# A change to a kernel

A Trainium2 kernel in raw Bass. Each change is traced through the code before it is run; then its result is given, and at the end why.

## The inputs

From the reference program:

~~~python
D_MODEL = 1024
BATCH = 1
SEQ = 256
DEPTH = 2
N_MEM = 256
D_FF = 2816
EPS = 1e-6
GLA_HEADS = 4
GLA_DK = D_MODEL // 2 // GLA_HEADS
GLA_DV = D_MODEL // GLA_HEADS
GLA_GATE_RANK = 16
GLA_GATE_TAU = 16.0
GLA_CHUNK = 64
MLA_HEADS = 8
MLA_Q_RANK = 384
MLA_KV_RANK = 256
MLA_NOPE = 128
MLA_ROPE = 64
MLA_DV = 128
ROPE_BASE = 10000.0
Q_BLOCK = 128
MEM_HEADS = 4
MEM_DH = 128
MEM_Q_WIDTH = MEM_HEADS * MEM_DH
MIX_WIDTH = D_MODEL + MEM_Q_WIDTH
GLA_WIDTHS = (GLA_HEADS * GLA_DK, GLA_HEADS * GLA_DK, GLA_HEADS * GLA_DV,
              GLA_GATE_RANK, GLA_HEADS * GLA_DV, MEM_Q_WIDTH)
GLA_IN = sum(GLA_WIDTHS)
GLA_SPLITS = tuple(int(c) for c in np.cumsum(GLA_WIDTHS)[:-1])
MLA_WIDTHS = (MLA_Q_RANK, MLA_KV_RANK, MLA_ROPE, MEM_Q_WIDTH)
MLA_IN = sum(MLA_WIDTHS)
MLA_SPLITS = tuple(int(c) for c in np.cumsum(MLA_WIDTHS)[:-1])
N_GLA = (DEPTH + 1) // 2
N_MLA = DEPTH // 2
HEAD_DIM = 64
N_TOK_HEADS = 12
N_KV_HEADS = 3
GQA_GROUP = N_TOK_HEADS // N_KV_HEADS
def setup_inputs(seed=0):
    out = dict(first_inputs(seed))
    for name, value in second_inputs(seed + 1).items():
        if name != "x":
            out[name + "_2"] = value
    return out
def setup_inputs(seed=0):
    import zlib
    import numpy as np
    out = dict(_drawn_inputs(seed))
    spreads = {}
    factors = {'ffn1_norm': 2.892,
     'ffn2_norm': 3.92,
     'mem_norm': 8.0,
     'memq_norm': 8.0,
     'memk_norm': 8.0,
     'gla_out_norm': 4.428,
     'mla_q_norm': 8.0,
     'mla_kv_norm': 7.179,
     'mla_qn_norm': 8.0,
     'mla_qr_norm': 8.0,
     'mla_kn_norm': 8.0,
     'mla_kr_norm': 8.0,
     'mem_norm_g_2': 6.487,
     'g_mix_post_2': 20.883,
     'attn_sink_2': 64.0,
     'qk_norm_g_2': 38.906,
     'g_ffn_pre_2': 10.334,
     'g_ffn_post_2': 22.27}
    for name, (base, spread) in spreads.items():
        noise = np.random.default_rng([zlib.crc32(name.encode()), seed]).standard_normal(out[name].shape)
        drawn = base * np.exp(spread * noise) if base else spread * noise
        out[name] = __import__('jax').numpy.asarray(drawn.astype(out[name].dtype))
    for name, factor in factors.items():
        out[name] = (out[name] * factor).astype(out[name].dtype)
    return out
~~~

## The kernel

This version passes the check below. Parts that the changes do not touch are left out, as marked.

~~~python
from contextlib import ExitStack
import numpy as np
import concourse.bass as bass
from concourse import mybir
ALU = mybir.AluOpType
ACT = mybir.ActivationFunctionType
F32 = mybir.dt.float32
F32R = mybir.dt.float32r
U32 = mybir.dt.uint32
AX_X = mybir.AxisListType.X
P = 128
S = 256
TT = S // P
D = 1024
KD = D // P
# ... lines 16 to 19 left out
NB = 4
RAW, RING, LEAD = 3, 6, 3
GH, GDK, GDV, GC, GTAU, GRANK = 4, 128, 256, 64, 16.0, 16
MH, NOPE, ROPE, MDV, QR, KVR = 8, 128, 64, 128, 384, 256
XH, XD = 4, 128
CW = QR + KVR + ROPE
QH, KH, HD = 12, 3, 64
# ... lines 27 to 32 stand in the diff
    return np.cos(ang), np.sin(ang)
# ... lines 34 to 41 left out
    cc, sc = rotation(pos % 64, HD // 2, 10000.0)
# ... lines 43 to 88 left out
    at, col, index = {}, 0, {"act": 0, "dve": 0}
# ... lines 90 to 94 left out
STAT, STAT_W = statistics()
# ... lines 96 to 116 left out
        self.w, self.units, self.turn = w, [], {}
    def rows(self, m, per=1):
        k, c = m.shape
        tiles = m.reshape(k // P, P, c)
# ... lines 121 to 125 left out
    def columns(self, m):
        u = np.zeros((P, KD, P), np.float32)
        u[:, :, :m.shape[1]] = m.reshape(KD, P, -1).transpose(1, 0, 2)
        self.units.append(u.reshape(P, UNIT))
    def norm(self, *_):
        pass
# ... lines 132 to 184 left out
def build(nc, units, x_in, mem_in, mem2_in, const_in, gain_in, row_in, alpha_in, post_in, out):
    NU = units.shape[0]
    with ExitStack() as ctx:
        def sb(name, shape, dt=F32):
            return ctx.enter_context(nc.sbuf_tensor(name, shape, dt))
        def sem(name):
            return ctx.enter_context(nc.semaphore(name))
        ps = ctx.enter_context(nc.psum_tensor("ps", [P, 8, 512], F32))
        ps_y = ps[:, 0:4, :].rearrange("p (t j) c -> p t (j c)", t=TT)
# ... lines 194 to 197 left out
        rows = sb("rows", [P, TT, D])
        junk = sb("junk", [P, D])
        act_hi = sb("act_hi", [P, 12, S], F32R)
        act_lo = sb("act_lo", [P, 12, S], F32R)
        sil = sb("sil", [P, 2, S])
        hid = sb("hid", [P, 2, S])
# ... lines 204 to 206 left out
        prob = sb("prob", [P, NB, TT, S])
        probT = sb("probT", [P, 2, TT, S])
        kmT = sb("kmT", [P, 4, S])
        vm = sb("vm", [P, TT, 512])
# ... lines 211 to 216 stand in the diff
        row = sb("row", [P, ROW_W])
        alpha = sb("alpha", [GRANK, 512])
        lowT = sb("lowT", [GRANK, S])
        decay = sb("decay", [P, 4 * GH])
        sums = sb("sums", [P, STAT_W])
# ... lines 222 to 227 stand in the diff
        es = sb("es", [P, NB, TT])
# ... lines 229 to 231 left out
        ident = c_("ident")
        def a_(at, n):
            return arena[:, at:at + n]
        def stat(name, t=rstd):
            _, _, _, col, cols, _ = STAT[name]
            return t[:, col:col + cols]
        raw_landed = [sem(f"raw_landed{n}") for n in range(RAW)]
        x_landed = sem("x_landed")
# ... lines 240 to 244 left out
        unit_used = sem("unit_used")
        ss_act = sem("ss_act")
        ss_dve = sem("ss_dve")
        mean_ready = sem("mean_ready")
        rstd_ready = sem("rstd_ready")
        half_ready = sem("half_ready")
        rows_ready = sem("rows_ready")
        turned = sem("turned")
        turn_hi = sem("turn_hi")
        turn_taken = sem("turn_taken")
# ... lines 255 to 260 stand in the diff
        hid_lo_ready = sem("hid_lo_ready")
# ... lines 262 to 275 left out
        junked = sem("junked")
        out_landed = sem("out_landed")
        block = ctx.enter_context(nc.Block())
        G_Q, G_K, G_A, G_B, G_C, G_QI, G_KJ, G_QX, G_KD, G_V = (1024 * n for n in range(10))
        G_KDT, G_S, G_STATE, G_R = 0, 1024, 2048, 5120
        M_QN, M_QR, M_KN, M_KR, M_C, M_Q = 0, 2048, 3072, 5120, 5376, 6784
        B_P, B_QT, B_KD, B_KT = 0, 2816, 4352, 5120
# ... lines 283 to 285 left out
        g_v, g_r = arena3(G_V, TT, 1024), arena3(G_R, TT, 1024)
# ... lines 287 to 289 left out
        m_c = arena3(M_C, TT, CW)
        m_q = arena3(M_Q, TT, MH * (NOPE + ROPE))
        m_kv = arena3(M_Q, TT, MH * (NOPE + MDV))
        m_qnT, m_qrT, m_knT, m_krT = (arena3(M_QN, MH, S), arena3(M_QR, MH // 2, S), arena3(M_KN, MH, S),
                                      a_(M_KR, S))
        b_p, b_qT, b_kT = arena3(B_P, TT, INW), arena3(B_QT, QH // 2, S), arena3(B_KT, KH, S)
# ... lines 296 to 335 left out
        def turn_tiles(src, n, width=P):
            return [[src[:, t, k * width:(k + 1) * width] for t in range(TT)] for k in range(n)]
        @block.sync
        def _(sp):
# ... lines 340 to 344 left out
            for u in range(RING):
                if u >= RAW:
                    sp.wait_ge(lo_ready, u - RAW + 1)
                load(u, u % RAW)
            loops = NU // RING - 1
            with sp.Fori(1, loops + 1) as i:
                for k in range(RING):
                    sp.wait_ge(lo_ready, i * RING + (k - RAW + 1))
                    sp.dma_start(raw[:, k % RAW, :],
                                 units[bass.ds(i * RING + k, 1)].rearrange("o p c -> p (o c)")
                                 ).then_inc(raw_landed[k % RAW], 16)
# ... lines 356 to 363 stand in the diff
            class Stages:
                posts = xs = 0
                def stats(self, *names):
                    for name in names:
                        n, index, who, col, cols, mean = STAT[name]
                        pool.wait_ge(ss_act if who == "act" else ss_dve, index)
                        nc.gpsimd.tensor_scalar(means[:, col:col + cols], sums[:, col:col + cols], 1.0 / mean, EPS,
                                                ALU.mult, ALU.add).then_inc(mean_ready, 1)
                        pool.wait_ge(mean_ready, n)
                        nc.gpsimd.tensor_tensor(rstd[:, col:col + cols], means[:, col:col + cols],
                                                minus_half[:, 0:cols], ALU.pow).then_inc(rstd_ready, 1)
                def load_memory(self, src):
                    pool.dma_start(mem_rows, src).then_inc(mem_landed, 16)
                def norm_beside_memory(self, name, _g, _k, m):
                    self.stats(name)
                def norm(self, name, *_):
# ... lines 380 to 385 stand in the diff
                def end(self, end):
                    if end.startswith(("post", "fpost")):
                        pool.wait_ge(x_ready, self.xs)
                        pool.dma_start(gpost[:], post_in[self.posts:self.posts + 1, :].partition_broadcast(P)
# ... lines 390 to 396 stand in the diff
                    self.stats("memk1", "cq", "ckv", "kr", "qn", "qr", "kn")
# ... lines 398 to 401 left out
                def out(self, _n, end):
                    self.end(end)
                def gqa(self, b):
# ... lines 405 to 413 stand in the diff
            act.dma_start(row[:], row_in.partition_broadcast(P)).then_inc(params_landed, 16)
            act.dma_start(alpha[:], alpha_in).then_inc(params_landed, 16)
# ... lines 416 to 423 stand in the diff
                    act.wait_ge(act_step, self.steps)
                def projected(self, n):
                    self.used += n
                    act.wait_ge(unit_used, self.used)
                def split(self, n):
                    for _ in range(n):
                        u = self.u
                        if u >= NU:
                            return
                        act.wait_ge(raw_landed[u % RAW], 16 * (u // RAW + 1))
                        if u >= RING:
                            act.wait_ge(unit_used, u - RING + 1)
                        nc.scalar.activation(whi[:, u % RING, :], raw[:, u % RAW, :], ACT.Copy).then_inc(hi_ready, 1)
                        self.u += 1
# ... lines 438 to 446 left out
                def squares(self, name, src):
                    for t, s_ in enumerate(src):
                        n, col = STAT[name][1], STAT[name][3]
                        self.square(s_, sums[:, col + t:col + t + 1], t == len(src) - 1)
                def square(self, src, total_, last):
                    if self.junked:
                        act.wait_ge(junked, self.junked)
                    ins = nc.scalar.activation(junk[:, 0:src.shape[-1]], src, ACT.Square, accum_out=total_)
                    ins.then_inc(junked, 1)
                    self.junked += 1
# ... lines 457 to 477 stand in the diff
                    self.squares(name, [x[:, t, :] for t in range(TT)])
                    self.split(4)
# ... lines 480 to 500 left out
                        self.take_hi(range(at, at + 4), 4)
# ... lines 502 to 518 stand in the diff
                    def two_chunks(i, left=RING):
                        for cc in range(2):
                            for k3 in range(3):
                                if 3 * cc + k3 >= left:
                                    continue
                                u = u0 + 3 * cc + k3
                                act.wait_ge(raw_landed[u % RAW], i * (16 * RING // RAW) + 16 * (u // RAW + 1))
# ... lines 526 to 532 stand in the diff
                    for i in range(loops, (CH - 2) // 2):
                        two_chunks(i, NU - u0 - i * RING)
# ... lines 535 to 540 left out
                    self.end(end)
# ... lines 542 to 549 stand in the diff
                    self.end(end)
                def gla(self):
                    self.split(9)
                    self.projected(9)
                    nc.scalar.activation(a_(G_Q, 1024), ps[:, 0:2, :].rearrange("p a b -> p (a b)"), ACT.Copy,
                                         scale=GDK ** -0.5).then_inc(evac_act, 1)
# ... lines 556 to 563 left out
                    for dst, src, sc in ((G_QI, G_A, 1), (G_KJ, G_A, -1), (G_QX, G_B, 1), (G_KD, G_C, 1)):
                        nc.scalar.activation(a_(dst, 1024), a_(src, 1024), ACT.Exp,
                                             scale=sc / GTAU).then_inc(gla_act, 1)
                    self.projected(8)
# ... lines 568 to 575 stand in the diff
                    for t in range(TT):
# ... lines 577 to 581 left out
                    self.take_hi([at + k % 2 for k in range(KD)], 0)
# ... lines 583 to 613 stand in the diff
                    n, base = len(jobs), self.jobs
                    for s in range(n + 5):
                        if 1 <= s <= n:
                            j, job = s - 1, jobs[s - 1]
                            act.wait_ge(top_ready, base + j + 1)
# ... lines 619 to 642 left out
        def _(dve):
            V = nc.vector
            class Stages:
                u = used = g = th = ea = xs = gu = jobs = rr = steps = posts = 0
                def step(self, ins):
                    ins.then_inc(dve_step, 1)
                    self.steps += 1
                    dve.wait_ge(dve_step, self.steps)
# ... lines 651 to 653 left out
                def split(self, n):
                    for _ in range(n):
                        u = self.u
                        if u >= NU:
                            return
                        dve.wait_ge(hi_ready, u + 1)
                        V.tensor_tensor(wlo[:, u % RING, :], raw[:, u % RAW, :], whi[:, u % RING, :].bitcast(F32),
                                        ALU.subtract).then_inc(lo_ready, 1)
                        self.u += 1
# ... lines 663 to 674 left out
                def take(self, dsts):
                    for pair in pairs(dsts):
                        self.g += 1
                        dve.wait_ge(turned, self.g)
                        for n, (d, col) in enumerate(pair):
                            src = ps[:, 6 + (self.g - 1) % 2, n * S:(n + 1) * S]
                            if col is None:
                                ins = V.tensor_copy(d, src)
                            else:
                                ins = V.tensor_scalar(d, src, gain[:, col:col + 1], None, ALU.mult)
                        ins.then_inc(turn_taken, 1)
                def scaled(self, name, src):
                    n, _, _, col, _, _ = STAT[name]
                    dve.wait_ge(rstd_ready, n)
# ... lines 689 to 703 stand in the diff
                    n, _, _, col, cols, _ = STAT[name]
# ... lines 705 to 745 left out
                def ffn(self, name, g, k, end, m=None):
# ... lines 747 to 768 stand in the diff
                    u0 = self.u
                    def two_chunks(i, left=RING):
                        for cc in range(2):
                            for k3 in range(3):
                                u = u0 + 3 * cc + k3
                                if 3 * cc + k3 < left:
                                    dve.wait_ge(hi_ready, i * RING + (u + 1))
                                    V.tensor_tensor(wlo[:, u % RING, :], raw[:, u % RAW, :],
                                                    whi[:, u % RING, :].bitcast(F32),
# ... lines 778 to 783 stand in the diff
                        two_chunks(i)
# ... lines 785 to 794 left out
                def end(self, end):
                    dve.wait_ge(unit_used, self.used)
                    if self.xs == 0:
# ... lines 798 to 824 stand in the diff
                    self.end(end)
                def gla(self):
# ... lines 827 to 829 left out
                    V.tensor_copy(lowT[:], ps[0:GRANK, 4, 0:S]).then_inc(gla_dve, 1)
                    V.tensor_copy(a_(G_K, 1024), ps[:, 2:4, :].rearrange("p a b -> p (a b)")).then_inc(evac_dve, 1)
# ... lines 832 to 873 left out
                    for n in range(3):
                        dve.wait_ge(gla_pe, 3 + n)
                        for h in range(GH):
                            if n == 0:
                                ins = V.tensor_copy(g_state[:, h, 0, :], u4[:, h, :])
                            else:
                                ins = V.scalar_tensor_tensor(out=g_state[:, h, n, :], in0=g_state[:, h, n - 1, :],
                                                             scalar=decay[:, 4 * h + n:4 * h + n + 1],
# ... lines 882 to 889 stand in the diff
                    for t in range(TT):
# ... lines 891 to 904 left out
                def rotate(self, v, heads, half, cos, sin):
# ... lines 906 to 912 left out
                    self.step(V.tensor_tensor(d_, v[:, :, 1, :], cb, ALU.mult))
                    V.tensor_tensor(v[:, :, 0, :], a, b, ALU.subtract)
# ... lines 915 to 923 stand in the diff
                        for t in range(TT):
                            ins = V.tensor_scalar(rows[:, t, a:b], m_c[:, t, a:b], rstd[:, col + t:col + t + 1],
                                                  None, ALU.mult)
# ... lines 927 to 934 stand in the diff
# ... lines 935 to 939 left out
                    n, _, _, col, _, _ = STAT["kr"]
# ... lines 941 to 955 left out
                    self.step(ins)
                    V.tensor_copy(m_c[:, 1, 0:512], rows[:, 1, 0:512]).then_inc(rows_ready, 1)
# ... lines 958 to 965 stand in the diff
                    self.scale_heads("kn", kn, kn, MH, NOPE).then_inc(rows_ready, 1)
# ... lines 967 to 976 stand in the diff
# ... lines 977 to 1002 left out
                def attention(self, jobs):
                    n, base = len(jobs), self.jobs
                    for s in range(n + 5):
# ... lines 1006 to 1017 left out
                                V.tensor_scalar(top[:, j % NB, :], inv[:, j % NB, :], -job["scale"], None,
                                                ALU.mult).then_inc(top_ready, 1)
                            else:
                                self.step(V.tensor_scalar(inv[:, j % NB, :], inv[:, j % NB, :], job["scale"], job["sink"],
                                                          ALU.mult, ALU.max))
# ... lines 1023 to 1035 left out
                        if s >= 5:
                            j, job = s - 5, jobs[s - 5]
                            a, m = job["rows"]
                            dve.wait_ge(head_hi, base + j + 1)
# ... lines 1040 to 1044 left out
        @block.tensor
# ... lines 1046 to 1052 stand in the diff
                    self.u += 1
                    return u % RING
                def banks_free(self):
                    if self.ea:
                        pe.wait_ge(evac_act, self.ea)
                    if self.ed:
                        pe.wait_ge(evac_dve, self.ed)
                    if self.xs:
                        pe.wait_ge(x_ready, self.xs)
                def turn(self, tiles):
                    for pair in pairs(tiles):
                        self.g += 1
                        if self.g > 2:
                            pe.wait_ge(turn_taken, self.g - 2)
                        for n, tile in enumerate(pair):
                            for t in range(TT):
                                at = n * S + t * P
                                ins = T.transpose(ps[:, 6 + (self.g - 1) % 2, at:at + P], tile[t], ident)
                        ins.then_inc(turned, 1)
                def ready_rows(self, n):
                    self.rr += n
# ... lines 1074 to 1082 stand in the diff
                    pieces = [(a, min(width, a + 512)) for a in range(0, width, 512)]
                    for k in range(n_kt):
                        if k in between:
                            between[k]()
                        if k % per == 0:
                            slot = self.unit()
                        w0 = (k % per) * width
                        first, last = k == 0, k == n_kt - 1
                        for t in range(TT):
                            tok = slice(t * P, (t + 1) * P)
                            hi, lo = act_hi[:, kt0 + k, tok], act_lo[:, kt0 + k, tok]
                            for a_part, w_part, s0, s1 in ((hi, whi, True, False), (hi, wlo, False, False),
                                                           (lo, whi, False, True)):
                                for j, (a, b) in enumerate(pieces):
                                    ins = T.matmul(ps[:, 2 * t + j, 0:b - a], a_part,
                                                   w_part[:, slot, w0 + a:w0 + b],
                                                   start=first and s0, stop=last and s1)
                        if k % per == per - 1 or last:
                            ins.then_inc(unit_used, 1)
# ... lines 1102 to 1127 left out
                def ffn(self, name, g, k_, end, m=None):
                    if self.u == 0:
# ... lines 1130 to 1147 stand in the diff
                        for t in range(TT):
                            tok = slice(t * P, (t + 1) * P)
                            for h_part, w_part, s0, s1 in ((hid_hi, whi, True, False), (hid_hi, wlo, False, False),
                                                           (hid_lo, whi, False, True)):
                                for j in range(2):
                                    ins = T.matmul(ps[:, 2 * t + j, :], h_part[:, c % 2, tok],
                                                   w_part[:, slot, j * 512:(j + 1) * 512],
# ... lines 1155 to 1162 stand in the diff
                    u += 5
# ... lines 1164 to 1170 stand in the diff
                    if m is not None:
                        self.turn_memory(m, 1)
# ... lines 1173 to 1187 stand in the diff
                    for m in range(2 * GH + 1):
                        slot = self.unit()
                        out_ = ps[:, m // 2, (m % 2) * S:(m % 2 + 1) * S]
# ... lines 1191 to 1257 left out
                def mla(self):
# ... lines 1259 to 1278 left out
                    self.ready_rows(1)
# ... lines 1280 to 1285 stand in the diff
                        self.memory_keys(2)
                    self.project(KD, INW - 1024, 2)
# ... lines 1288 to 1294 left out
                def attention(self, jobs):
# ... lines 1296 to 1298 left out
                    for s in range(n + 4):
# ... lines 1300 to 1318 left out
                        if s >= 4:
                            j, job = s - 4, jobs[s - 4]
                            pe.wait_ge(probT_ready, base + j + 1)
                            if j >= 2:
                                pe.wait_ge(head_lo, base + j - 1)
                            a, m = job["rows"]
                            for k in range(TT):
                                ins = T.matmul(head_out(j, a, m), job["v"][k], probT[:, j % 2, k, :],
                                               start=k == 0, stop=k == TT - 1)
# ... lines 1328 to 1334 stand in the diff
def kernel(**inputs):
# ... lines 1336 to 1345 left out
    rows = np.concatenate([w["mla_qr_norm"].ravel(), w["mla_kr_norm"].ravel(), w["qk_norm_g_2"].ravel(),
                           w["attn_sink_2"].ravel()])[None]
# ... lines 1348 to 1362 left out
~~~

## The check

Each version is built for the chip and then run in the instruction-level simulator with its race detector on. The run must end, and the outputs must be finite and agree with the reference within bounds. A version can fail by a data race, a semaphore race, a deadlock, NaN or inf, wrong values, a read of memory that it has not written, or a refusal by the build. The simulator fills memory that was never written with NaN and refuses most reads of bytes that still belong to an earlier tile.

## Change 1, to the kernel above

~~~diff
--- before.py
+++ after.py
@@ -27,6 +27,7 @@
 QW, KW, MW = QH * HD, KH * HD, 4 * HD
 INW = QW + 2 * KW + MW
 MASKED = -1e30
+HALF = [slice(0, 512), slice(512, D)]
 def rotation(pos, dims, theta):
     inv = (1.0 / theta ** (np.arange(0, dims, 2, dtype=np.float32) / np.float32(dims))).astype(np.float32)
     ang = pos.astype(np.float32)[:, None] * inv[None, :]
@@ -211,6 +212,9 @@
         qm = sb("qm", [P, TT, 512])
         km = qm
         qmT = sb("qmT", [P, 4, S])
+        diag = prob[:, 0].rearrange("p t s -> p (t s)")[:, 0:S]
+        inv_rms = prob[:, 1, 0, :]
+        scaled = prob[:, 2:4]
         gpost = sb("gpost", [P, D])
         const = sb("const", [P, CONST_W])
         gain = sb("gain", [P, GAIN_W])
@@ -222,6 +226,7 @@
         means = sb("means", [P, STAT_W])
         rstd = sb("rstd", [P, STAT_W])
         minus_half = sb("minus_half", [P, 32])
+        ones = sb("ones", [P, P])
         top = sb("top", [P, NB, TT])
         total = sb("total", [P, NB, TT])
         inv = sb("inv", [P, NB, TT])
@@ -255,6 +260,10 @@
         evac_act = sem("evac_act")
         evac_dve = sem("evac_dve")
         x_ready = sem("x_ready")
+        diag_ready = sem("diag_ready")
+        scaled_ready = sem("scaled_ready")
+        post_row = sem("post_row")
+        post_square = sem("post_square")
         sil_ready = sem("sil_ready")
         hid_ready = sem("hid_ready")
         hid_hi_ready = sem("hid_hi_ready")
@@ -356,8 +365,13 @@
             for u in range((loops + 1) * RING, NU):
                 sp.wait_ge(lo_ready, u - RAW + 1)
                 load(u, u % RAW)
+            for n in range(2):
+                sp.wait_ge(x_ready, XS - 1 + n)
+                sp.dma_start(out[:, :, HALF[n]], x[:, :, HALF[n]]).then_inc(out_landed, 16)
+            sp.wait_ge(out_landed, 32)
         @block.gpsimd
         def _(pool):
+            nc.gpsimd.memset(ones[:], 1.0)
             nc.gpsimd.memset(minus_half[:], -0.5).then_inc(half_ready, 1)
             pool.wait_ge(half_ready, 1)
             pool.dma_start(mem_rows, mem_in).then_inc(mem_landed, 16)
@@ -380,6 +394,11 @@
                     self.stats(name)
                 def ffn(self, name, _g, _k, end, m=None):
                     self.stats(name)
+                    pool.wait_ge(rstd_ready, STAT[name][0])
+                    r = stat(name)
+                    for t in range(TT):
+                        ins = nc.gpsimd.tensor_scalar(diag[:, t * P:(t + 1) * P], ident, r[:, t:t + 1], None, ALU.mult)
+                    ins.then_inc(diag_ready, 1)
                     if m is not None:
                         self.stats(f"mem{m}")
                     self.end(end)
@@ -390,7 +409,7 @@
                                        ).then_inc(post_landed, 16)
                         self.posts += 1
                         self.stats(end)
-                    self.xs += 1
+                    self.xs += 2
                 def gla(self):
                     self.stats("memk0", "gla")
                 def mla(self):
@@ -405,9 +424,6 @@
                     if b == 1:
                         self.stats("bqk")
             model(Stages())
-            pool.wait_ge(x_ready, XS)
-            pool.dma_start(out, x[:]).then_inc(out_landed, 16)
-            pool.wait_ge(out_landed, 16)
         @block.scalar
         def _(act):
             act.dma_start(const[:, P:], const_in[:, P:]).then_inc(params_landed, 16)
@@ -416,8 +432,7 @@
             class Stages:
                 u = used = 0
                 g = th = 0
-                pd = xs = gu = hd = rs = jobs = mems = steps = 0
-                junked = 0
+                xs = gu = jobs = steps = junked = posts = 0
                 def step(self, ins):
                     ins.then_inc(act_step, 1)
                     self.steps += 1
@@ -457,21 +472,19 @@
                     if last:
                         act.wait_ge(junked, self.junked)
                         nc.scalar.nop().then_inc(ss_act, 1)
-                def norm(self, name, g, k, src=None):
-                    if src is None:
-                        src = x
-                        if self.xs:
-                            act.wait_ge(x_ready, self.xs)
-                        else:
-                            act.wait_ge(x_landed, 16)
-                    self.squares(name, [src[:, t, :] for t in range(TT)])
+                def norm(self, name, g, k):
                     at = GAIN_AT[g] + k
                     self.take_hi(range(at, at + KD), 0)
-                def project(self, units_, dst, width):
+                    self.squares(name, [x[:, t, :] for t in range(TT)])
+                def project(self, units_, dst, name=None):
                     self.split(units_)
                     self.projected(units_)
+                    scale = 1.0
+                    if name is not None:
+                        act.wait_ge(rstd_ready, STAT[name][0])
+                        scale = stat(name)[:, 0:1]
                     for a, b, d in dst:
-                        ins = nc.scalar.activation(d[:, 0, :], ps_y[:, 0, a:b], ACT.Copy)
+                        ins = nc.scalar.activation(d[:, 0, :], ps_y[:, 0, a:b], ACT.Copy, scale=scale)
                     ins.then_inc(evac_act, 1)
                 def norm_beside_memory(self, name, g, k, m):
                     act.wait_ge(x_ready, self.xs)
@@ -502,17 +515,18 @@
                 def ffn(self, name, g, k, end, m=None):
                     if self.u == 0:
                         act.wait_ge(params_landed, 80)
-                    self.norm(name, g, k)
                     if self.u == 0:
                         self.split(LEAD)
-                    def chunk(c, i, i2, base, used):
-                        act.wait_ge(unit_used, i * RING + used)
-                        nc.scalar.activation(sil[:, c % 2, :], ps[:, 4 + c % 2, 0:S], ACT.Silu).then_inc(sil_ready, 1)
+                    self.norm(name, g, k)
+                    def chunk(c, i2, base):
+                        act.wait_ge(scaled_ready, base + 1 + i2)
+                        nc.scalar.activation(sil[:, c % 2, :], scaled[:, c % 2, 0, :], ACT.Silu).then_inc(sil_ready, 1)
                         act.wait_ge(hid_ready, base + 1 + i2)
                         nc.scalar.activation(hid_hi[:, c % 2, :], hid[:, c % 2, :], ACT.Copy).then_inc(hid_hi_ready, 1)
+                    self.g += 1
                     for c in range(2):
-                        self.split(2 + c)
-                        chunk(c, 0, 0, self.gu + c, self.used + 2 + 2 * c)
+                        self.split(3 - c)
+                        chunk(c, 0, self.gu + c)
                         if c == 1 and m is not None:
                             self.turn_memory(m, 0)
                     u0 = self.u
@@ -526,7 +540,7 @@
                                 act.wait_ge(unit_used, i * RING + (u - RING + 1))
                                 nc.scalar.activation(whi[:, u % RING, :], raw[:, u % RAW, :],
                                                      ACT.Copy).then_inc(hi_ready, 1)
-                            chunk(cc, i, i * 2, self.gu + 2 + cc, self.used + 5 + 3 * cc + 2)
+                            chunk(cc, i * 2, self.gu + 2 + cc)
                     loops = min((CH - 2) // 2, (NU - u0) // RING)
                     with act.Fori(0, loops) as i:
                         two_chunks(i)
@@ -542,8 +556,15 @@
                 def end(self, end):
                     if end.startswith(("post", "fpost")):
                         act.wait_ge(unit_used, self.used)
-                        self.squares(end, [ps_y[:, t, :] for t in range(TT)])
-                    self.xs += 1
+                        _, _, _, col, _, _ = STAT[end]
+                        for t in range(TT):
+                            act.wait_ge(*((junked, self.junked) if t == 0 else (post_row, self.posts + 1)))
+                            nc.scalar.activation(junk[:], ps_y[:, t, :], ACT.Square,
+                                                 accum_out=sums[:, col + t:col + t + 1]).then_inc(post_square, 1)
+                            act.wait_ge(post_square, 2 * self.posts + t + 1)
+                        nc.scalar.nop().then_inc(ss_act, 1)
+                        self.posts += 1
+                    self.xs += 2
                 def out(self, n, end):
                     self.split(n)
                     self.used += n
@@ -568,8 +589,8 @@
                     nc.scalar.activation(g_v[:, 0, :], ps_y[:, 0, :], ACT.Copy).then_inc(evac_act, 1)
                     self.memory_keys(0)
                     self.g += 2
-                    self.project(8, [(0, 1024, g_r)], 1024)
-                    self.project(4, [(0, 512, qm)], 512)
+                    self.project(8, [(0, 1024, g_r)])
+                    self.project(4, [(0, 512, qm)])
                     act.wait_ge(evac_dve, self.pd_dve())
                     nc.scalar.activation(a_(G_R, 2048), a_(G_R, 2048), ACT.Silu).then_inc(gla_act, 1)
                     act.wait_ge(gla_pe, 6)
@@ -583,31 +604,32 @@
                 def pd_dve(self):
                     return EVAC_DVE_GLA
                 def mla(self):
-                    self.project(8, [(0, CW, m_c)], CW)
+                    self.project(8, [(0, CW, m_c)])
                     self.memory_keys(1)
                     act.wait_ge(evac_dve, EVAC_DVE_C)
                     act.wait_ge(evac_act, EVAC_DVE_C)
                     self.squares("cq", [m_c[:, t, 0:QR] for t in range(TT)])
                     self.squares("ckv", [m_c[:, t, QR:QR + KVR] for t in range(TT)])
                     self.squares("kr", [m_c[:, t, QR + KVR:] for t in range(TT)])
-                    self.project(4, [(0, 512, qm)], 512)
+                    self.project(4, [(0, 512, qm)])
                     self.take_hi([GAIN_AT["mla_q_norm"] + k for k in range(3)]
                                  + [GAIN_AT["mla_kv_norm"] + k for k in range(2)], 0)
-                    self.project(3, [(0, 1024, m_q[:, :, 0:1024])], 1024)
-                    self.project(2, [(0, 512, m_q[:, :, 1024:1536])], 512)
+                    self.project(3, [(0, 1024, m_q[:, :, 0:1024])])
+                    self.project(2, [(0, 512, m_q[:, :, 1024:1536])])
                     self.g += 4 + 2 + 1
-                    self.project(2, [(0, 1024, m_kv[:, :, 0:1024])], 1024)
-                    self.project(2, [(0, 1024, m_kv[:, :, 1024:2048])], 1024)
+                    self.project(2, [(0, 1024, m_kv[:, :, 0:1024])])
+                    self.project(2, [(0, 1024, m_kv[:, :, 1024:2048])])
                     self.g += 4
                     self.attention(mla_jobs())
                 def memory_heads(self, i):
                     self.g += 2
                     self.attention(memory_jobs(i))
                 def gqa(self, b):
-                    self.project(8, [(0, 1024, b_p[:, :, 0:1024])], 1024)
+                    rms = "pre1" if b == 1 else None
+                    self.project(8, [(0, 1024, b_p[:, :, 0:1024])], rms)
                     if b == 0:
                         self.memory_keys(2)
-                    self.project(4, [(0, INW - 1024, b_p[:, :, 1024:INW])], INW - 1024)
+                    self.project(4, [(0, INW - 1024, b_p[:, :, 1024:INW])], rms)
                     self.g += 3 + 2 + 1
                     self.attention(gqa_jobs(b))
                 def attention(self, jobs):
@@ -689,15 +711,19 @@
                     for t in range(TT):
                         V.tensor_scalar(rows[:, t, 0:src.shape[-1]], src[:, t, :], rstd[:, col + t:col + t + 1], None,
                                         ALU.mult).then_inc(rows_ready, 1)
-                def norm(self, name, g, k, src=None):
-                    self.scaled(name, x if src is None else src)
+                def norm(self, name, g, k):
                     at = GAIN_AT[g] + k
                     self.take_lo(range(at, at + KD), 0)
-                def project(self, units_, dst, width):
+                def project(self, units_, dst, name=None):
                     self.split(units_)
                     self.projected(units_)
+                    if name is not None:
+                        dve.wait_ge(rstd_ready, STAT[name][0])
                     for a, b, d in dst:
-                        ins = V.tensor_copy(d[:, 1, :], ps_y[:, 1, a:b])
+                        if name is None:
+                            ins = V.tensor_copy(d[:, 1, :], ps_y[:, 1, a:b])
+                        else:
+                            ins = V.tensor_scalar(d[:, 1, :], ps_y[:, 1, a:b], stat(name)[:, 1:2], None, ALU.mult)
                     ins.then_inc(evac_dve, 1)
                     self.ea += 1
                 def square_sums(self, name, src, heads, width, tmp):
@@ -747,22 +773,32 @@
                     if self.u == 0:
                         dve.wait_ge(params_landed, 80)
                         dve.wait_ge(x_landed, 16)
-                    self.norm(name, g, k)
                     if self.u == 0:
                         self.split(LEAD)
+                    self.norm(name, g, k)
                     def hidden(c, i2, base):
                         dve.wait_ge(sil_ready, base + 1 + i2)
-                        V.tensor_tensor(hid[:, c % 2, :], sil[:, c % 2, :], ps[:, 4 + c % 2, S:2 * S],
+                        V.tensor_tensor(hid[:, c % 2, :], sil[:, c % 2, :], scaled[:, c % 2, 1, :],
                                         ALU.mult).then_inc(hid_ready, 1)
+                    def scale(c, i, i2, base, used):
+                        dve.wait_ge(unit_used, i * RING + used)
+                        V.tensor_tensor(scaled[:, c % 2], ps[:, 4 + c % 2, :].rearrange("p (e s) -> p e s", e=2),
+                                        inv_rms.unsqueeze(1).to_broadcast([P, 2, S]), ALU.mult
+                                        ).then_inc(scaled_ready, 1)
                     def low(c, i2, base):
                         dve.wait_ge(hid_hi_ready, base + 1 + i2)
                         V.tensor_tensor(hid_lo[:, c % 2, :], hid[:, c % 2, :], hid_hi[:, c % 2, :].bitcast(F32),
                                         ALU.subtract).then_inc(hid_lo_ready, 1)
                     self.split(2)
+                    self.take([(inv_rms, None)])
+                    dve.wait_ge(turn_taken, self.g)
+                    scale(0, 0, 0, self.gu, self.used + 2)
+                    self.split(1)
                     hidden(0, 0, self.gu)
                     self.split(1)
                     low(0, 0, self.gu)
-                    self.split(2)
+                    scale(1, 0, 0, self.gu + 1, self.used + 4)
+                    self.split(1)
                     hidden(1, 0, self.gu + 1)
                     if m is not None:
                         self.turn_memory(m, 0)
@@ -778,6 +814,8 @@
                                                     ALU.subtract).then_inc(lo_ready, 1)
                                 if k3 == 0:
                                     low(cc + 1, i * 2, self.gu + 1 + cc)
+                                if k3 == 1:
+                                    scale(cc, i, i * 2, self.gu + 2 + cc, self.used + 7 + 3 * cc)
                             hidden(cc, i * 2, self.gu + 2 + cc)
                     loops = min((CH - 2) // 2, (NU - u0) // RING)
                     with dve.Fori(0, loops) as i:
@@ -798,27 +836,24 @@
                         dve.wait_ge(x_landed, 16)
                     if end.startswith(("post", "fpost")):
                         n, _, _, col, _, _ = STAT[end]
-                        dve.wait_ge(rstd_ready, n)
                         self.posts += 1
                         dve.wait_ge(post_landed, 16 * self.posts)
-                        for t in range(TT):
-                            ins = V.scalar_tensor_tensor(out=rows[:, t, :], in0=ps_y[:, t, :],
-                                                         scalar=rstd[:, col + t:col + t + 1], in1=gpost[:],
-                                                         op0=ALU.mult, op1=ALU.mult)
-                        ins.then_inc(evac_dve, 1)
-                        self.ea_dve_wait()
-                        ins = V.tensor_tensor(x[:], x[:], rows[:], ALU.add)
+                        V.tensor_tensor(rows[:, 1, :], ps_y[:, 1, :], gpost[:], ALU.mult).then_inc(post_row, 1)
+                        dve.wait_ge(post_square, 2 * self.posts - 1)
+                        self.step(V.tensor_tensor(rows[:, 0, :], ps_y[:, 0, :], gpost[:], ALU.mult))
+                        dve.wait_ge(rstd_ready, n)
+                        for h in HALF:
+                            for t in range(TT):
+                                ins = V.scalar_tensor_tensor(out=x[:, t, h], in0=rows[:, t, h],
+                                                             scalar=rstd[:, col + t:col + t + 1], in1=x[:, t, h],
+                                                             op0=ALU.mult, op1=ALU.add)
+                            ins.then_inc(x_ready, 1)
                     else:
-                        ins = V.scalar_tensor_tensor(out=x[:], in0=ps_y, scalar=0.5 if end == "half" else 1.0,
-                                                     in1=x[:], op0=ALU.mult, op1=ALU.add)
-                        ins.then_inc(x_ready, 1)
-                        self.xs += 1
-                        return
-                    ins.then_inc(x_ready, 1)
-                    self.xs += 1
-                evs = 0
-                def ea_dve_wait(self):
-                    self.step(V.nop() if False else V.memset(inv[:, 0, 0:1], 0.0))
+                        for h in HALF:
+                            V.scalar_tensor_tensor(out=x[:, :, h], in0=ps_y[:, :, h],
+                                                   scalar=0.5 if end == "half" else 1.0, in1=x[:, :, h],
+                                                   op0=ALU.mult, op1=ALU.add).then_inc(x_ready, 1)
+                    self.xs += 2
                 def out(self, n, end):
                     self.split(n)
                     self.used += n
@@ -882,8 +917,8 @@
                                                              in1=u4[:, h, :], op0=ALU.mult, op1=ALU.add)
                         ins.then_inc(gla_dve, 1)
                         dve.wait_ge(gla_dve, 9 + n)
-                    self.project(8, [(0, 1024, g_r)], 1024)
-                    self.project(4, [(0, 512, qm)], 512)
+                    self.project(8, [(0, 1024, g_r)])
+                    self.project(4, [(0, 512, qm)])
                     dve.wait_ge(gla_act, 6)
                     n, _, _, col, _, _ = STAT["gla"]
                     dve.wait_ge(rstd_ready, n)
@@ -915,9 +950,9 @@
                     self.step(V.tensor_tensor(v[:, :, 1, :], c_2, d_, ALU.add))
                 def mla(self):
                     self.norm_memory_keys(1)
-                    self.project(8, [(0, CW, m_c)], CW)
+                    self.project(8, [(0, CW, m_c)])
                     self.memory_keys(1)
-                    self.project(4, [(0, 512, qm)], 512)
+                    self.project(4, [(0, 512, qm)])
                     for name, a, b in (("cq", 0, QR), ("ckv", QR, QR + KVR)):
                         n, _, _, col, _, _ = STAT[name]
                         dve.wait_ge(rstd_ready, n)
@@ -927,8 +962,8 @@
                     ins.then_inc(rows_ready, 1)
                     self.take_lo([GAIN_AT["mla_q_norm"] + k for k in range(3)]
                                  + [GAIN_AT["mla_kv_norm"] + k for k in range(2)], 0)
-                    self.project(3, [(0, 1024, m_q[:, :, 0:1024])], 1024)
-                    self.project(2, [(0, 512, m_q[:, :, 1024:1536])], 512)
+                    self.project(3, [(0, 1024, m_q[:, :, 0:1024])])
+                    self.project(2, [(0, 512, m_q[:, :, 1024:1536])])
                     dve.wait_ge(evac_act, self.ea)
                     q4 = m_q.rearrange("p t (h w) -> p t h w", h=MH)
                     qn, qr = q4[:, :, :, 0:NOPE], q4[:, :, :, NOPE:]
@@ -958,8 +993,8 @@
                     self.take([(m_qnT[:, h, :], GAIN_AT["mla_qn_norm"]) for h in range(MH)])
                     self.take([(m_qrT[:, h, :], None) for h in range(MH // 2)])
                     self.take([(m_krT, None)])
-                    self.project(2, [(0, 1024, m_kv[:, :, 0:1024])], 1024)
-                    self.project(2, [(0, 1024, m_kv[:, :, 1024:2048])], 1024)
+                    self.project(2, [(0, 1024, m_kv[:, :, 0:1024])])
+                    self.project(2, [(0, 1024, m_kv[:, :, 1024:2048])])
                     dve.wait_ge(evac_act, self.ea)
                     kn = m_kv.rearrange("p t (h w) -> p t h w", h=MH)[:, :, :, 0:NOPE]
                     self.square_sums("kn", kn, MH, NOPE, rows)
@@ -967,10 +1002,11 @@
                     self.take([(m_knT[:, h, :], GAIN_AT["mla_kn_norm"]) for h in range(MH)])
                     self.attention(mla_jobs())
                 def gqa(self, b):
-                    self.project(8, [(0, 1024, b_p[:, :, 0:1024])], 1024)
+                    rms = "pre1" if b == 1 else None
+                    self.project(8, [(0, 1024, b_p[:, :, 0:1024])], rms)
                     if b == 0:
                         self.memory_keys(2)
-                    self.project(4, [(0, INW - 1024, b_p[:, :, 1024:INW])], INW - 1024)
+                    self.project(4, [(0, INW - 1024, b_p[:, :, 1024:INW])], rms)
                     dve.wait_ge(evac_act, self.ea)
                     H = QH + KH
                     qk = b_p[:, :, 0:H * HD].rearrange("p t (h w) -> p t h w", h=H)
@@ -1046,7 +1082,7 @@
         def _(pe):
             T = nc.tensor
             class Stages:
-                u = g = pd = ea = ed = xs = gu = jobs = rr = 0
+                u = g = ea = ed = xs = gu = jobs = rr = diags = 0
                 def unit(self):
                     u = self.u
                     pe.wait_ge(lo_ready, u + 1)
@@ -1074,9 +1110,19 @@
                     pe.wait_ge(rows_ready, self.rr)
                 def all_taken(self):
                     pe.wait_ge(turn_taken, self.g)
-                def norm(self, name, g, k, src=None):
-                    self.ready_rows(2)
-                    self.turn(turn_tiles(rows, KD))
+                def norm(self, name, g, k):
+                    def half(n):
+                        if self.xs:
+                            pe.wait_ge(x_ready, self.xs - 1 + n)
+                        else:
+                            pe.wait_ge(x_landed, 16)
+                    tiles = turn_tiles(x, KD)
+                    half(0)
+                    self.turn(tiles[0:4])
+                    half(1)
+                    self.turn(tiles[4:6])
+                def norm_last(self):
+                    self.turn(turn_tiles(x, KD)[6:8])
                 def project(self, n_kt, width, per=1, kt0=0, between={}):
                     self.banks_free()
                     self.all_taken()
@@ -1130,18 +1176,31 @@
                         pe.wait_ge(params_landed, 80)
                     self.norm(name, g, k_)
                     self.banks_free()
-                    self.all_taken()
-                    def columns(slot, out_, last_inc=None):
+                    def columns(slot, out_, first=False):
                         for k in range(KD):
+                            if first:
+                                if k == 2:
+                                    self.norm_last()
+                                if k % 2 == 0:
+                                    pe.wait_ge(turn_taken, turned0 + k // 2 + 1)
                             w = slice(k * P, (k + 1) * P)
                             T.matmul(out_, whi[:, slot, w], act_hi[:, k, :], start=k == 0, stop=False)
                             T.matmul(out_, whi[:, slot, w], act_lo[:, k, :], start=False, stop=False)
                             ins = T.matmul(out_, wlo[:, slot, w], act_hi[:, k, :], start=False, stop=k == KD - 1)
                         return ins
-                    def gate_up(c, slots, i, waits):
+                    turned0 = self.g - 3
+                    self.diags += 1
+                    def gate_up(c, slots, i, waits, first=False):
                         for n, slot in enumerate(slots):
                             pe.wait_ge(lo_ready, waits[n] + i * RING)
-                            columns(slot, ps[:, 4 + c % 2, n * S:(n + 1) * S]).then_inc(unit_used, 1)
+                            if first and n == 1 and c == 1:
+                                pe.wait_ge(diag_ready, self.diags)
+                                self.g += 1
+                                pe.wait_ge(turn_taken, self.g - 2)
+                                T.matmul(ps[:, 6 + (self.g - 1) % 2, 0:S], ones[:], diag, start=True, stop=True
+                                         ).then_inc(turned, 1)
+                            columns(slot, ps[:, 4 + c % 2, n * S:(n + 1) * S], first and c == 0 and n == 0
+                                    ).then_inc(unit_used, 1)
                     def down(c, slot, i, wait, base, first=False, last=False):
                         pe.wait_ge(hid_lo_ready, base + i * 2)
                         pe.wait_ge(lo_ready, wait + i * RING)
@@ -1155,8 +1214,8 @@
                                                    start=first and s0, stop=last and s1)
                         ins.then_inc(unit_used, 1)
                     u, gu = self.u, self.gu
-                    gate_up(0, [u % RING, (u + 1) % RING], 0, [u + 1, u + 2])
-                    gate_up(1, [(u + 2) % RING, (u + 3) % RING], 0, [u + 3, u + 4])
+                    gate_up(0, [u % RING, (u + 1) % RING], 0, [u + 1, u + 2], first=True)
+                    gate_up(1, [(u + 2) % RING, (u + 3) % RING], 0, [u + 3, u + 4], first=True)
                     down(0, (u + 4) % RING, 0, u + 5, gu + 1, first=True)
                     if m is not None:
                         self.turn_memory(m, 0)
@@ -1164,7 +1223,7 @@
                     with pe.Fori(0, (CH - 2) // 2) as i:
                         for cc in range(2):
                             v = u + 3 * cc
-                            pe.wait_ge(hid_ready, gu + cc + 1 + i * 2)
+                            pe.wait_ge(scaled_ready, gu + cc + 1 + i * 2)
                             gate_up(cc, [v % RING, (v + 1) % RING], i, [v + 1, v + 2])
                             down(cc + 1, (v + 2) % RING, i, v + 3, gu + 2 + cc)
                     u += 3 * (CH - 2)
@@ -1173,15 +1232,11 @@
                     down(CH - 1, u % RING, 0, u + 1, gu + CH, last=True)
                     self.u = u + 1
                     self.gu += CH
-                    self.xs += 1
-                    if end != "half":
-                        self.ed += 1
+                    self.xs += 2
                 def out(self, n, end):
                     pe.wait_ge(head_lo, self.jobs)
                     self.project(n, 1024)
-                    self.xs += 1
-                    if end != "add":
-                        self.ed += 1
+                    self.xs += 2
                 def gla(self):
                     self.banks_free()
                     self.all_taken()
@@ -1280,6 +1335,8 @@
                     self.turn([[m_kv[:, t, h * 256:h * 256 + NOPE] for t in range(TT)] for h in range(MH)])
                     self.attention(mla_jobs())
                 def gqa(self, b):
+                    if b == 1:
+                        self.norm_last()
                     self.project(KD, 1024)
                     self.evacs(1, 1)
                     if b == 0:
@@ -1328,7 +1385,7 @@
                             ins.then_inc(head_done, 1)
                     self.jobs += n
             model(Stages())
-XS = 10
+XS = 20
 EVAC_DVE_GLA = 5
 EVAC_DVE_C = 7
 EVAC_ACT_GLA = 2
~~~

### Trace

1. Hunks in order.
   - `HALF` adds two 512-column slices.
   - `diag`, `inv_rms` and `scaled` become views of `prob` slots 0, 1 and 2:4. `ones` [P,P] is new.
   - Four semaphores are new: `diag_ready`, `scaled_ready`, `post_row`, `post_square`.
   - Sync stores `out` in two halves. Pool loses its store, fills `ones`, and builds `diag` in `ffn`.
   - `xs` goes up by 2 per end on every engine, and `XS` becomes 20.
   - ACT `norm` takes first and squares afterwards. `project` gets an optional RMS scale. `chunk` waits `scaled_ready`. The post end has its own squares.
   - DVE `norm` stops scaling, `scale` is added in `ffn`, and `end` is rewritten.
   - PE turns `x` itself, three pairs early and one in `norm_last`; it multiplies `ones` by `diag` into bank 6 or 7, and drops `ed` for post ends.

2. New views. `prob` is [P,4,2,256]. `diag` is slot 0 flattened to 512 and cut to 256, `inv_rms` is 256 columns of slot 1, and `scaled[:, c % 2]` is [P,2,256]. They do not overlap. The method name `scaled` in the DVE class does not hide the outer view, because a method body skips class scope. `ones` adds 512 bytes per partition; the full total cannot be formed from the printed lines.

3. Who writes `ones` and `ident` before use? Pool issues `memset(ones[:], 1.0)` before everything else, and PE reads after `diag_ready`, raised by a later Pool instruction. The Trainium skill on GPSIMD says each core starts instruction N+1 only after its own share of N, and an instruction completes when all eight are done. A later completion therefore covers `ones`. `ident` on Pool follows `ss_act`, which ACT raises after `act.wait_ge(params_landed, 80)`. `rstd` is covered by the new `rstd_ready` wait.

4. First FFN, u=0. Could the delayed fourth pair deadlock? ACT `take_hi` needs four `turned`; PE issues three, then the fourth at `k == 2` of the first column group, after `lo_ready` 1. With `split(LEAD)` moved before `norm` on ACT and DVE, units 0 to 2 are split first, so `lo_ready` reaches 3. In later FFNs the printed splits equal the units consumed, so the lead stays 3.

5. Turn counts. Let G be the count before norm. Three pairs give `self.g`=G+3, so `turned0`=G. At k=0 PE waits G+1. At k=2 `norm_last` takes g to G+4 and waits G+2; then k=2, 4, 6 wait G+2, G+3, G+4. The `ones` product is G+5 and waits G+3, the last user of its bank. ACT adds 1 to `g`, and DVE's single `take` adds 1. The counts agree, and the open accumulation stays in bank 4 while the transposes use 6 and 7.

6. Prologue splits from start unit s, with s..s+2 ready.
   - After its squares, ACT splits s+3, s+4, s+5. Their raw slots need lo of s, s+1, s+2, all done.
   - DVE's `split(2)` gives lo for s+3 and s+4, so PE passes `lo_ready` s+4 before the `diag` product.
   - DVE then takes `inv_rms`, waits its own `turn_taken`, and runs `scale(0)` at used+2.
   - It splits s+5 and does `hidden(0)`. ACT finishes chunk 0 and splits s+6 and s+7; the last needs `unit_used` s+2 and lo of s+4.
   - DVE splits s+6, does `low(0)`, runs `scale(1)` at used+4, splits s+7, does `hidden(1)`.
   
   Each side has split five, as before; no cycle appears.

7. The loop. PE order makes `unit_used` 4 after two gate/up pairs, 5 after down(0), 7 after gate_up(2), 8 after down(1), 10 after gate_up(3). `scale` waits `used + 7 + 3 * cc`, which is 7 then 10, plus 6 per trip. On trip 0 DVE writes lo of s+8, runs `low(1)`, writes lo of s+9, then waits 7. PE gate_up(2) needs s+5, s+6 and `scaled_ready` gu+1, all available. ACT's s+10 needs `unit_used` s+5, supplied by down(0). Trip i shifts each unit number by 6. On a final trip with few units left, `scale` stands outside the `left` test, so it still runs for both chunks.

8. Buffer reuse. PE rewrites bank 4+c%2 for chunk c after `scaled_ready` gu+c-1, which marks chunk c-2's read finished. ACT dropped its `unit_used` wait: can `hid_hi` be overwritten under PE's down(c-2)? `scaled_ready` for c is raised by an instruction that followed that `unit_used` wait on DVE, and that value includes down(c-2). For c=2, 7 covers down(0) at 5. `scaled` slot c%2 is rewritten after `hidden(c-2)`, which itself waited on ACT's Silu.

9. Moved reads of `x`. ACT squares no longer wait `x_ready`. PE waits `self.xs - 1` for tiles 0 to 3 and `self.xs` for the rest, or `x_landed` the first time; ACT has seen all four `turned`, so the squares follow both halves. DVE's next write of `x` in an FFN follows `inv_rms`, hence `ss_act`; with `pre1` it follows `rstd_ready`.

10. Post end. ACT reads ps_y t=0 (banks 0,1) while DVE reads t=1 (banks 2,3). Can they meet on a bank? ACT moves to t=1 only after `post_row` posts+1. DVE moves to t=0 after `post_square` 2*posts-1 with posts already raised: 1 the first time, 3 the second, exactly ACT's t=0 increments. ACT waits each square's completion, so `junk` has no overlap and the sequencer nop is preceded by `post_square`. `rows` row 0 is closed by `self.step`, and row 1 is an earlier instruction of the same FIFO. PE's reuse of banks 0 to 3 is covered by `x_ready`, as both reads precede the rstd. The dropped `evac_dve` increments match the dropped PE `ed`.

11. Constants and output. Ten ends now raise 20. Sync waits 19 and 20, and `out_landed` 32 demands both stores in full. `EVAC_DVE_GLA` and `EVAC_DVE_C` would move only if a post end preceded them; the gains named post belong to the second input set, after GLA and MLA. The `model` body is left out.

12. Second GQA. `norm` leaves one pair, and `if b == 1: self.norm_last()` issues it before `project`, whose `all_taken` covers it. ACT row 0 and DVE row 1 scale by rstd columns 0 and 1 after `rstd_ready`. GLA, MLA and b=0 stay unscaled, so they must come through `norm_beside_memory`; its PE and DVE bodies are left out. An ACTIVATE takes a per-partition pointer scale, by the Trainium skill on ScalarE.

13. Values. `ones.T @ diag` places rstd of token s in column s on every partition. Scaling gate and up after the matmul equals scaling x before it, since rstd is per token. The [P,2,S] operand on DVE has one PSUM input and one SBUF broadcast, which is legal.

14. No fault remains standing. The riskiest new access is the reuse of `hid_hi` and banks 4 and 5 without ACT's own `unit_used` wait; `dve.wait_ge(unit_used, i * RING + used)` ahead of `scaled_ready` closes it for `hid_hi`, and PE's own wait for `scaled_ready` closes it for the banks. The residual doubt is in unseen callers of `norm` and the space total. The forecast is a pass.

Verdict before the run: it passes the check (chance of passing: 84 in 100).

### Result

The version passed the check.

## Why change 1 passed

A near version failed with a data race:

~~~text
RaceCondition: Single-core race (core 0)
READ(prob) without proper synchronization with prior op WRITE(prob) which is DVE instruction #14, but this READ is only synchronized with DVE instructions through #12.
Prior Instruction I-2011 : DVE TensorCopy wait:S[turned]>=5 out=[dt.float32@prob_set+512:[[2048, 128], [1, 256]]] in=[dt.float32@ps_set+3072:[[4096, 128], [1, 256]]]  update:S[turn_taken]++1
Current Instruction I-2013 : DVE TensorTensor wait:S[unit_used]>=2 out=[dt.float32@prob_set+1024:[[2048, 128], [1, 512]]] in=[dt.float32@ps_set+2048:[[4096, 128], [1, 512]], dt.float32@prob_set+512:[[2048, 128], [0, 2], [1, 256]]] op=AluOpType.mult  update:S[scaled_ready]++1
~~~

From that version to this one:

~~~diff
--- before.py
+++ after.py
@@ -524,6 +524,7 @@
                         act.wait_ge(hid_ready, base + 1 + i2)
                         nc.scalar.activation(hid_hi[:, c % 2, :], hid[:, c % 2, :], ACT.Copy).then_inc(hid_hi_ready, 1)
+                    self.g += 1
                     for c in range(2):
-                        self.split(2 + c)
+                        self.split(3 - c)
                         chunk(c, 0, self.gu + c)
                         if c == 1 and m is not None:
@@ -791,4 +792,5 @@
                     self.split(2)
                     self.take([(inv_rms, None)])
+                    dve.wait_ge(turn_taken, self.g)
                     scale(0, 0, 0, self.gu, self.used + 2)
                     self.split(1)
~~~

The weakest spot is the first use of `inv_rms`. `self.take([(inv_rms, None)])` copies the row from PSUM into `prob` on DVE, and `scale(0, 0, 0, self.gu, self.used + 2)` reads it on the same engine straight afterwards. This version puts `dve.wait_ge(turn_taken, self.g)` between them. `take` raises `self.g` to the number of its own pair, and its last copy increments `turn_taken`, so the wait holds until that copy has completed.

The near version lacks this line, and its message names the pair. I-2011 is the TensorCopy from `ps_set+3072` into `prob_set+512`, with `turned` >= 5 and an increment of `turn_taken`. I-2013 is the TensorTensor reading `prob_set+512` for `scaled_ready`. Its only printed wait is `unit_used` >= 2, raised by PE, and the read was synchronized only through DVE #12 while the write was #14.

The deciding rule, which the message applies and the Trainium skill on VectorE states, is that order on one DVE queue does not by itself make a read after a write safe; here the race detector asks for a wait on the write's completion. The page measured stale same-engine reads on trn2. The first wait also covers the later reads, since `inv_rms` is written once per `ffn`.

The other two differing places are on ACT and do not touch the pair in this message. `self.g += 1` keeps ACT's turn count level with PE and DVE. `self.split(3 - c)` matters for order: with `self.split(2 + c)`, ACT would wait for `hid_ready` of chunk 0 with only s+3 and s+4 split, while DVE's `self.split(1)` before `hidden(0)` waits for s+5. By the printed code that is a deadlock, which lies after the race that stopped the near version.

The trace in hindsight. The forecast was right. 

Step 6 meets the deciding place: DVE "takes `inv_rms`, waits its own `turn_taken`, and runs `scale(0)`". It records the wait only as part of an order check for cycles, not as what stops a stale read. Step 14 ranked another access, the reuse of `hid_hi` and banks 4 and 5, as the riskiest.

Recounted: the `ones` product is turn G+5, the fifth with G=0, in bank 6, as the near message shows; `scale` waits 7 and 10; sync waits 19 and 20.

Step 12 relied on the left-out bodies of `norm_beside_memory`, and step 11 on the left-out `model`. The pass settles those for the simulator only; the build, which did not refuse the version, settles the space doubt.

To carry over. When a change makes one Vector instruction write an SBUF row that a following Vector instruction reads, look for a wait or an explicit drain between them that shows the write complete, such as a wait on the writer's own completion increment; a wait on another engine's semaphore, such as `unit_used` here, does not cover it unless that engine had itself waited for the write before its increment.
